# A change to a kernel

A Trainium2 kernel in Tile for eight cores. Each change is traced through the code before it is run; then its result is given, and at the end why.

## The inputs

From the reference program:

~~~python
D_MODEL = 1024
BATCH = 1
SEQ = 512
DEPTH = 1
PLE_DIM = 256
GRID_W = 64
ATTN_HEAD_DIM = 64
ATTN_HEADS = (D_MODEL // 2) // ATTN_HEAD_DIM
ATTN_KV_HEADS = ATTN_HEADS // 4
RET_HEAD_DIM = 128
RET_HEADS = (D_MODEL // 2) // RET_HEAD_DIM
ATTN_Q_W = ATTN_HEADS * ATTN_HEAD_DIM
ATTN_KV_W = ATTN_KV_HEADS * ATTN_HEAD_DIM
RET_W = RET_HEADS * RET_HEAD_DIM
IN_SPLITS = (ATTN_Q_W, ATTN_KV_W, ATTN_KV_W, RET_W, RET_W, RET_W, RET_W, D_MODEL, D_MODEL)
IN_W = ATTN_Q_W + 2 * ATTN_KV_W + 4 * RET_W + 2 * D_MODEL
D_FF = 4 * D_MODEL
Q_BLOCK = 128
RET_CHUNK = 128
ROPE_THETA = 10000.0
NORM_EPS = 1e-6
GN_EPS = 1e-5
kernel_name = "hybrid_gqa_retention_gated_encoder"
_drawn_inputs = setup_float32
def setup_float32(seed: int = 0) -> dict:
    key = jax.random.key(0)
    ks = jax.random.split(key, 20)
    f32 = jnp.float32
    def w(k, shape, fan_in):
        return jax.random.normal(k, shape, f32) * (fan_in ** -0.5)
    def gain(k, shape):
        return 1.0 + 0.05 * jax.random.normal(k, shape, f32)
    gamma0 = 1.0 - 2.0 ** (-5.0 - jnp.arange(RET_HEADS, dtype=f32))
    logit0 = jnp.log(gamma0) - jnp.log1p(-gamma0)
    decay_logit = logit0[None, None, :] + 0.05 * jax.random.normal(ks[5], (DEPTH, 2, RET_HEADS), f32)
    return {
        "x": jax.random.normal(ks[0], (BATCH, SEQ, D_MODEL), f32),
        "p": jax.random.normal(ks[1], (DEPTH, BATCH, SEQ, PLE_DIM), f32),
        "mix_norm": gain(ks[2], (DEPTH, D_MODEL)),
        "w_in": w(ks[3], (DEPTH, D_MODEL, IN_W), D_MODEL),
        "attn_q_norm": gain(ks[4], (DEPTH, ATTN_HEAD_DIM)),
        "attn_k_norm": gain(ks[6], (DEPTH, ATTN_HEAD_DIM)),
        "ret_decay_logit": decay_logit,
        "ret_norm_gain": gain(ks[7], (DEPTH, RET_W)),
        "w_attn_o": w(ks[8], (DEPTH, ATTN_Q_W, D_MODEL), ATTN_Q_W),
        "w_ret_o": w(ks[9], (DEPTH, RET_W, D_MODEL), RET_W),
        "w_out": w(ks[10], (DEPTH, D_MODEL, D_MODEL), D_MODEL),
        "mlp_norm": gain(ks[11], (DEPTH, D_MODEL)),
        "w_up": w(ks[12], (DEPTH, D_MODEL, D_FF), D_MODEL),
        "w_down": w(ks[13], (DEPTH, D_FF, D_MODEL), D_FF),
        "ple_norm": gain(ks[14], (DEPTH, D_MODEL)),
        "w_ple_gate": w(ks[15], (DEPTH, D_MODEL, D_MODEL), D_MODEL),
        "w_ple": w(ks[16], (DEPTH, PLE_DIM, D_MODEL), PLE_DIM),
        "final_norm": gain(ks[17], (D_MODEL,)),
    }
def setup_float32(seed=0):
    import zlib
    import numpy as np
    out = dict(_drawn_inputs(seed))
    spreads = {}
    factors = {'attn_q_norm': 8.0, 'attn_k_norm': 8.0, 'ret_norm_gain': 3.557, 'ple_norm': 27.29}
    for name, (base, spread) in spreads.items():
        noise = np.random.default_rng([zlib.crc32(name.encode()), seed]).standard_normal(out[name].shape)
        drawn = base * np.exp(spread * noise) if base else spread * noise
        out[name] = __import__('jax').numpy.asarray(drawn.astype(out[name].dtype))
    for name, factor in factors.items():
        out[name] = (out[name] * factor).astype(out[name].dtype)
    return out
def setup_inputs():
    return {k: jnp.asarray(v).astype(jnp.bfloat16) for k, v in setup_float32(0).items()}
~~~

## The kernel

This version passes the check below. Parts that the changes do not touch are left out, as marked.

~~~python
import ml_dtypes
import numpy as np
import concourse.bass as bass
from concourse import mybir
from concourse.kernels.custom_comms.operand import DstId, remote_transfer
from concourse.libnrt import PhysicalAddress, get_dma_mask_from_physical, logical_to_physical_core_id
G8 = [list(range(8))]
BF = mybir.dt.bfloat16
F32 = mybir.dt.float32
AF = mybir.ActivationFunctionType
ALU = mybir.AluOpType
AX = mybir.AxisListType
CORES = ("core_a", "core_b", "hbm")
def input_shard_spec():
    return {
        "p": (None, None, CORES, None),
        "w_up": (None, None, CORES),
        "w_down": (None, CORES, None),
    }
def _rope(head_dim):
    n = head_dim // 4
    freqs = (10000.0 ** (-np.arange(n, dtype=np.float32) / n)).astype(np.float32)
    row = np.repeat(np.arange(8, dtype=np.float32), 64)
    col = np.tile(np.arange(64, dtype=np.float32), 8)
    ang = np.concatenate([row[:, None] * freqs, col[:, None] * freqs], -1)
    return np.cos(ang).astype(np.float32), np.sin(ang).astype(np.float32)
def _tables():
# ... lines 28 to 42 left out
                    if it == 0:
                        sel[hf, g % 128, g // 128, p] = 1.0
    bf = ml_dtypes.bfloat16
    return (np.ascontiguousarray(ta.reshape(128, 256)), tq.reshape(256, 256).astype(bf), sel.reshape(256, 256).astype(bf), off.reshape(256, 1))
def kernel(tc, ins, outs):
    nc = tc.nc
    out = outs[0]
    ta_d, tq_d, sel_d, off_d = [nc.inline_tensor(t, name=n) for t, n in zip(_tables(), ("tab_a", "tab_q", "tab_sel", "tab_off"))]
    w_in = ins["w_in"]
    with tc.sbuf_pool(name="sb", bufs=1) as sb, tc.psum_pool(name="psp", bufs=8) as pp, \
            tc.manual_schedule(engines={mybir.EngineType.PE, mybir.EngineType.Activation, mybir.EngineType.DVE, mybir.EngineType.SP, mybir.EngineType.Pool}):
        SHARE = {"rl": "xn", "dn": "hT", "uT": "hTq", "mA": "qa", "mB": "qb", "zg0": "qn", "zg1": "dist",
                 "sm": "CT", "x1p": "ST", "yf": "junk1", "x2": "RB", "sq3": "junk0"}
        def T(shape, dt, name):
            return sb.tile(shape, dt, name=name, tag=SHARE.get(name, name))
        def PS(shape, dt, name):
            return pp.tile(shape, dt, name=name, tag="ps")
        g_rxs = [T([128, 8, 64], BF, f"g_rx{g}") for g in range(2)]
        kv_rx = T([128, 2, 512], BF, "kv_rx")
        oT_rx = T([128, 4, 64], BF, "oT_rx")
        ry_rx = T([128, 8, 32], BF, "ry_rx")
        z_rx = T([128, 4, 8, 2, 64], BF, "z_rx")
        PIECES = [(0, 2), (2, 2), (4, 2), (6, 1), (7, 1)]
        m_rx = [T([128, 8, n, 64], BF, f"m_rx{i}") for i, (_, n) in enumerate(PIECES)]
        out_rx = z_rx[:].rearrange("p a b c d -> p (a b c d)").rearrange("p (r d) -> p r d", r=8)
        shared = [t[:] for t in (kv_rx, *g_rxs, oT_rx, ry_rx, z_rx, *m_rx)]
        ones = T([128, 128], BF, "ones")
        nc.vector.memset(ones[:], 1.0)
        wz = T([128, 512], BF, "wz")
        nc.vector.memset(wz[:], 0.0)
        eps = T([128, 2], F32, "eps")
        nc.vector.memset(eps[:], 1e-6)
        ident = T([128, 128], BF, "ident")
        nc.gpsimd.affine_select(out=ident[:], in_=ones[:], compare_op=ALU.is_equal, fill=0.0, base=0,
                                pattern=[[-1, 128]], channel_multiplier=1)
        xn = T([128, 4, 1024], BF, "xn")
        gn8 = T([8, 128], BF, "gn8")
        gn16 = T([16, 128], BF, "gn16")
        nc.sync.dma_start(out=gn8[0:8, :], in_=ins["mix_norm"][0, :].rearrange("(k p) -> k p", p=128))
        for t in range(4):
            (nc.sync if t == 1 else nc.scalar).dma_start(out=xn[:, t, :], in_=ins["x"][0, t * 128:(t + 1) * 128, :])
        nc.scalar.preload_act_table_set("natural_log_exp_and_others")
        ta = T([128, 4, 2, 32], F32, "ta")
        aqk = T([128, 2, 64], BF, "aqk")
        pid = nc.sync.partition_id()
        vpid = nc.vector.partition_id()
        h = pid // 2
        hf = pid % 2
        kvh = pid // 4
        def wload(dst, col, n):
            nc.sync.dma_start(out=dst, in_=w_in[0, :, bass.ds(col, n)].rearrange("(k p) n -> p k n", p=128))
        wA = T([128, 8, 192], BF, "wA")
        wload(wA[:, :, 0:64], pid * 64, 64)
        wload(wA[:, :, 64:128], kvh * 64 + 512, 64)
        wload(wA[:, :, 128:192], kvh * 64 + 640, 64)
        nc.sync.dma_start(out=ta[:], in_=ta_d[:, :].rearrange("p (a b c) -> p a b c", a=4, b=2))
        nc.sync.dma_start(out=aqk[:, 0, :], in_=ins["attn_q_norm"][0, :].partition_broadcast(128))
        nc.sync.dma_start(out=aqk[:, 1, :], in_=ins["attn_k_norm"][0, :].partition_broadcast(128))
        dl = T([128, 2], BF, "dl")
        nc.sync.dma_start(out=dl[:], in_=ins["ret_decay_logit"][0, :, bass.ds(h, 1)].rearrange("a b -> (a b)").partition_broadcast(128))
        off = T([128, 1], F32, "off")
        nc.sync.dma_start(out=off[:], in_=off_d[bass.ds(hf * 128, 128), :])
        sel = T([128, 2, 128], BF, "sel")
        nc.sync.dma_start(out=sel[:], in_=sel_d[bass.ds(hf * 128, 128), :].rearrange("p (a b) -> p a b", a=2))
        wR = T([128, 8, 256], BF, "wR")
        wload(wR[:, :, 0:128], h * 128 + 1280, 128)
# ... lines 109 to 111 left out
        tqb = T([128, 2, 2, 64], BF, "tqb")
        nc.sync.dma_start(out=tqb[:], in_=tq_d[bass.ds(hf * 128, 128), :].rearrange("p (a b c) -> p a b c", a=2, b=2))
        wQ = T([128, 8, 256], BF, "wQ")
        wload(wQ[:, :, 0:128], h * 128 + 768, 128)
        wload(wQ[:, :, 128:256], h * 128 + 2304, 128)
        rgn = T([128, 128], BF, "rgn")
        nc.sync.dma_start(out=rgn[:], in_=ins["ret_norm_gain"][0, bass.ds(h * 128, 128)].partition_broadcast(128))
        xo = T([64, 1024], BF, "xo")
        nc.sync.dma_start(out=xo[:], in_=ins["x"][0, bass.ds(pid * 64, 64), :])
        wao = T([128, 4, 1024], BF, "wao")
        for j in range(4):
            nc.sync.dma_start(out=wao[:, j, :], in_=ins["w_attn_o"][0, :, :].rearrange("(r j p) n -> j r p n", r=8, j=4)[j])
        wro = T([128, 4, 1024], BF, "wro")
        wout = T([128, 8, 1024], BF, "wout")
        wup = T([128, 8, 512], BF, "wup")
        wdn = T([128, 4, 1024], BF, "wdn")
        wpg = T([128, 8, 1024], BF, "wpg")
        wpl = T([128, 2, 1024], BF, "wpl")
        pn = T([64, 256], BF, "pn")
        fgb = T([128, 512], BF, "fgb")
        def kload(dst, src, i, n, gate=None):
            if gate is not None:
                nc.vector.tensor_copy(out=dst[0:1, i, 0:1], in_=gate)
            nc.sync.dma_start(out=dst[:, i:i + n, :], in_=src[0, i * 128:(i + n) * 128, :].rearrange("(k p) n -> p k n", p=128))
        def load_wout(i, gate=None):
            g, hh = i // 2, i % 2
            dst = wout[:].rearrange("p (b k g) n -> p b g k n", b=2, g=2)[:, hh, g]
            if gate is not None:
                nc.vector.tensor_copy(out=dst[0:1, 0, 0:1], in_=gate)
            nc.sync.dma_start(out=dst, in_=ins["w_out"][0].rearrange("(b k g p) n -> b g p k n", b=2, g=2, p=128)[hh, g])
        for i, n in enumerate(("mlp_norm", "ple_norm")):
            nc.gpsimd.dma_start(out=gn16[i * 8:8 + i * 8, :], in_=ins[n][0, :].rearrange("(k p) -> k p", p=128))
        ident2 = T([128, 128], BF, "ident2")
        nc.gpsimd.tensor_scalar(out=ident2[:], in0=ident[:], scalar1=2.0, scalar2=None, op0=ALU.mult)
        pair = T([128, 128], F32, "pair")
        for a in range(2):
            nc.gpsimd.tensor_copy(out=pair[:, a * 64:a * 64 + 64], in_=ident[:, 0:64])
            nc.gpsimd.tensor_tensor(out=pair[:, a * 64:a * 64 + 64], in0=pair[:, a * 64:a * 64 + 64], in1=ident[:, 64:128], op=ALU.add)
        mhalf = T([128, 64], F32, "mhalf")
        nc.gpsimd.memset(mhalf[:], -0.5)
        def rsqrt_pool(dst, src, n, p=128):
            nc.gpsimd.tensor_tensor(out=dst, in0=src, in1=mhalf[0:p, 0:n], op=ALU.pow)
        def rsqrt_act(dst, src, scale):
            nc.scalar.activation(out=dst, in_=src, func=AF.Ln, scale=scale, bias=eps[:, 0:1])
            nc.scalar.activation(out=dst, in_=dst, func=AF.Exp, scale=-0.5)
        dist = T([128, 1024], F32, "dist")
        for a in range(2):
            nc.gpsimd.iota(dist[:, a * 512:a * 512 + 512].rearrange("p (b c d) -> p b c d", b=2, c=8), pattern=[[-256, 2], [64, 8], [1, 32]], base=-32 * a,
                           channel_multiplier=-1, allow_small_or_imprecise_dtypes=True)
        vv = T([128, 4, 65], BF, "vv")
        nc.gpsimd.memset(vv[:, :, 64:65], 1.0)
        qkT = T([65, 2, 512], BF, "qkT")
        nc.gpsimd.memset(qkT[64:65, 1, :], 1.0)
        def warm(n):
            pw = PS([128, 512], F32, "warm_ps")
            for i in range(n):
                nc.tensor.matmul(pw[:], ones[:], wz[:], start=True, stop=True)
        warm(7)
        with tc.collective(replica_groups=G8, shared_outs=shared, sems=5 + 4 + len(PIECES) + 4) as cc:
            sems = list(cc.sems)
            def send(dst, src, **kw):
                s = sems.pop(0)
                inc = cc.remote_dma_broadcast_einops(dst, src, remote_sem=s, **kw)
                cc.wait_inc(s, inc, acquire=[dst])
            def share2(dst, src):
                sem = sems.pop(0)
                for arm in tc.SwitchCoreId([mybir.EngineType.Pool], n=512):
                    rank = arm.logical % 8
                    transfers = []
                    for i, r in enumerate((rank, rank ^ 1)):
                        to = logical_to_physical_core_id(arm.logical - rank + r, arm.node_id_4, trn_type="TRN2")
                        pa = PhysicalAddress.from_phys(to)
                        mask = get_dma_mask_from_physical(arm.pa.phys, to)
                        mask = sum(1 << e for e in [e for e in range(16) if mask >> e & 1][i * 8:i * 8 + 8])
                        transfers.append(remote_transfer(dst_ids=[DstId(rid=pa.rid, pnc=pa.pnc)], dma_engine_mask=mask, remote_sem=sem.sem,
                                                         src=src, dst=dst[:, rank % 2]))
                    cc.remote_dma_fused(transfers)
                cc.wait_inc(sem, 16, acquire=[dst])
            QUARTER = [(slice(c * 64, c * 64 + 64), slice(e * 256, e * 256 + 256)) for e in range(2) for c in range(2)]
            def gather0(dst, src):
                four = [sems.pop(0) for _ in range(4)]
                for arm in tc.SwitchCoreId([mybir.EngineType.Pool], n=512):
                    rank = arm.logical % 8
# ... lines 195 to 197 left out
                    mask = sum(1 << e for e in [e for e in range(16) if mask >> e & 1][:8])
                    for i, sem in enumerate(four):
                        c2, ch = QUARTER[i]
                        cc.remote_dma(dst[c2, rank, ch], src[c2, ch], remote_sem=sem, pid=pa.pnc, routing_id=pa.rid, dma_engine_mask=mask)
                    if rank == 0:
                        for i, sem in enumerate(four):
                            c2, ch = QUARTER[i]
                            cc.wait_inc(sem, 64, acquire=[dst[c2, :, ch]])
            gf = T([128, 24], F32, "gf")
            gps = PS([128, 8], BF, "gps")
# ... lines 208 to 213 left out
            def sq_act(t):
                nc.scalar.activation(out=junk[0][:], in_=xn[:, t, :], func=AF.Square, accum_out=ss1[:, t:t + 1])
            def sq_dve(t):
                nc.vector.scalar_tensor_tensor(out=junk[1][:], in0=xn[:, t, :], scalar=1.0, in1=xn[:, t, :], op0=ALU.mult,
                                               op1=ALU.mult, accum_out=ss1[:, t:t + 1])
            def xT(kt):
                ps = PS([128, 512], BF, "xT_ps")
                for t in range(4):
                    nc.tensor.transpose(ps[:, t * 128:(t + 1) * 128], xn[:, t, kt * 128:(kt + 1) * 128], ident[:])
                if kt % 3 == 0:
                    nc.scalar.activation(out=hT[:, kt, :], in_=ps[:], func=AF.Copy, scale=gf[:, kt:kt + 1])
                else:
                    nc.vector.tensor_scalar(out=hT[:, kt, :], in0=ps[:], scalar1=gf[:, kt:kt + 1], scalar2=None, op0=ALU.mult)
            warm(4)
            sq_act(0)
            sq_dve(1)
# ... lines 230 to 233 left out
            rsqrt_act(rstd1[:], ss1[:], 1.0 / 1024)
            warm(2)
            CT = T([128, 4, 2, 64], F32, "CT")
            ST = T([128, 4, 2, 64], F32, "ST")
            def tabA():
                for i in range(2):
                    g1 = aqk[:, i, 0:32].unsqueeze(1).broadcast_to([128, 4, 32])
                    g2 = aqk[:, i, 32:64].unsqueeze(1).broadcast_to([128, 4, 32])
                    nc.vector.tensor_tensor(out=CT[:, :, i, 0:32], in0=ta[:, :, 0, :], in1=g1, op=ALU.mult)
                    nc.gpsimd.tensor_tensor(out=CT[:, :, i, 32:64], in0=ta[:, :, 0, :], in1=g2, op=ALU.mult)
                    nc.vector.scalar_tensor_tensor(out=ST[:, :, i, 0:32], in0=ta[:, :, 1, :], scalar=-1.0, in1=g2, op0=ALU.mult, op1=ALU.mult)
                    nc.gpsimd.tensor_tensor(out=ST[:, :, i, 32:64], in0=ta[:, :, 1, :], in1=g1, op=ALU.mult)
            sqj = T([128, 4, 2, 64], F32, "sqj")
            ssq = T([128, 4, 2], F32, "ssq")
# ... lines 248 to 253 left out
            def projA(t):
                ps = psA[t]
                for kt in range(8):
                    nc.tensor.matmul(ps[:], hT[:, kt, t * 128:(t + 1) * 128], wA[:, kt, :], start=(kt == 0), stop=(kt == 7))
            def statA(t):
                nc.scalar.activation(out=sqj[:, t], in_=psA[t][:, 0:128].rearrange("p (a d) -> p a d", a=2), func=AF.Square, scale=rstd1[:, t:t + 1])
            def sumA(hh):
                s2 = slice(hh * 2, hh * 2 + 2)
                nc.vector.tensor_reduce(out=ssq[:, s2], in_=sqj[:, s2], axis=AX.X, op=ALU.add)
            def normA(hh):
                s2 = slice(hh * 2, hh * 2 + 2)
                rsqrt_act(rqk[:, s2], ssq[:, s2], 1.0 / 64)
                nc.vector.tensor_tensor(out=rqk[:, s2], in0=rqk[:, s2], in1=rstd1[:, s2].unsqueeze(2).broadcast_to([128, 2, 2]), op=ALU.mult)
                for t in (hh * 2, hh * 2 + 1):
                    nc.vector.tensor_tensor(out=qn[:, t], in0=psA[t][:, 0:128].rearrange("p (a d) -> p a d", a=2),
                                            in1=rqk[:, t].unsqueeze(2).broadcast_to([128, 2, 64]), op=ALU.mult)
            def evacV(t):
                nc.scalar.activation(out=vv[:, t, 0:64], in_=psA[t][:, 128:192], func=AF.Copy, scale=rstd1[:, t:t + 1])
            def ropeA(hh):
                s2 = slice(hh * 2, hh * 2 + 2)
                nc.vector.tensor_tensor(out=qa[:, s2], in0=qn[:, s2], in1=CT[:, s2], op=ALU.mult)
                nc.vector.tensor_tensor(out=qb[:, s2, :, 0:32], in0=qn[:, s2, :, 32:64], in1=ST[:, s2, :, 0:32], op=ALU.mult)
                nc.vector.tensor_tensor(out=qb[:, s2, :, 32:64], in0=qn[:, s2, :, 0:32], in1=ST[:, s2, :, 32:64], op=ALU.mult)
                nc.vector.tensor_tensor(out=qr[:, s2], in0=qa[:, s2], in1=qb[:, s2], op=ALU.add)
            def transA(hh):
                pt = PS([64, 2, 256], BF, "qkT_ps")
                for t2 in range(2):
                    t = hh * 2 + t2
                    for a in range(2):
                        nc.tensor.transpose(pt[:, a, t2 * 128:(t2 + 1) * 128], qr[:, t, a, :], ident[:])
                nc.vector.tensor_copy(out=qkT[0:64, :, hh * 256:(hh + 1) * 256], in_=pt[:])
# ... lines 285 to 289 left out
            def rope128(dst, a, b, src, tab, n):
                half = lambda ap, i: ap[:, :, i * 64:(i + 1) * 64]
                c2 = tab[:, :, 0, :].unsqueeze(2).broadcast_to([128, n, 2, 64])
                nc.vector.tensor_tensor(out=a.rearrange("p t (a d) -> p t a d", a=2), in0=src.rearrange("p t (a d) -> p t a d", a=2), in1=c2, op=ALU.mult)
# ... lines 294 to 298 left out
            def projK(it):
                ps = psK[it] = PS([128, 256], F32, "K_ps")
                for kt in range(8):
                    nc.tensor.matmul(ps[:], hTq[:, kt, it * 4:(it + 1) * 4, :].rearrange("p s r -> p (s r)"), wR[:, kt, :], start=(kt == 0), stop=(kt == 7))
            def evacK(it):
                ps = psK[it]
                r = rstdq[:, it:it + 1]
                nc.scalar.activation(out=rkf[:, it, :], in_=ps[:, 0:128], func=AF.Copy, scale=r)
                nc.scalar.activation(out=kx[:, 256 + it * 128:384 + it * 128], in_=ps[:, 128:256], func=AF.Copy, scale=r)
            def transK():
                pk = PS([128, 256], BF, "rkT_ps")
                for it in range(2):
                    nc.tensor.transpose(pk[:, it * 128:(it + 1) * 128], kr[:, it, :], ident[:])
                nc.scalar.copy(out=kx[:, 0:256], in_=pk[:])
                share2(kv_rx[:], kx[:])
            negm = T([128, 4], BF, "negm")
            PT = T([128, 4, 512], BF, "PT")
            def scoreS(t):
                ps = PS([128, 512], F32, "S_ps")
                nc.tensor.matmul(ps[:], qkT[0:64, 0, t * 128:(t + 1) * 128], qkT[0:64, 1, :], start=True, stop=True)
                nc.vector.tensor_reduce(out=negm[:, t:t + 1], in_=ps[:], axis=AX.X, op=ALU.max, negate=True)
            def rowmax(hh):
                psm = PS([1, 256], F32, "m_ps")
                for t2 in range(2):
                    t = hh * 2 + t2
                    nc.tensor.matmul(psm[:, t2 * 128:(t2 + 1) * 128], negm[:, t:t + 1], ident[:], start=True, stop=True)
                nc.scalar.copy(out=qkT[64:65, 0, hh * 256:hh * 256 + 256], in_=psm[:])
# ... lines 326 to 347 left out
            def transO():
                pst = PS([64, 512], BF, "oT_ps")
                for t in range(4):
                    nc.tensor.transpose(pst[:, t * 128:(t + 1) * 128], on[:, t, :], ident[:])
                nc.scalar.copy(out=oT[:], in_=pst[:])
                send(oT_rx[:], oT[:], rearrange="R (j p) (S f) -> S (R p) j f", sizes={"j": 4, "p": 16})
# ... lines 354 to 358 left out
            def decay_a():
                nc.scalar.activation(out=da[:], in_=dl[:], func=AF.Abs)
                nc.scalar.activation(out=da[:], in_=da[:], func=AF.Exp, scale=-1.0)
                nc.scalar.activation(out=da[:], in_=da[:], func=AF.Ln, bias=1.0)
            def decay():
                nc.vector.scalar_tensor_tensor(out=lg[:], in0=dl[:], scalar=0.0, in1=da[:], op0=ALU.min, op1=ALU.subtract)
                nc.vector.tensor_scalar(out=cst[:, 0:1], in0=off[:], scalar1=-1.0, scalar2=None, op0=ALU.mult)
                nc.vector.scalar_tensor_tensor(out=cst[:, 1:2], in0=lg[:, 0:1], scalar=-1.0, in1=lg[:, 1:2], op0=ALU.mult, op1=ALU.subtract)
                nc.vector.tensor_tensor(out=cst[:, 2:3], in0=cst[:, 0:1], in1=lg[:, 1:2], op=ALU.mult)
                nc.gpsimd.tensor_scalar(out=dw[:], in0=dist[:], scalar1=cst[:, 0:1], scalar2=cst[:, 1:2], op0=ALU.min, op1=ALU.mult)
                nc.gpsimd.tensor_scalar(out=dist[:], in0=dist[:], scalar1=lg[:, 0:1], scalar2=None, op0=ALU.mult)
            rgnh = T([128, 128], F32, "rgnh")
            def decay2():
                nc.gpsimd.tensor_tensor(out=dw[:], in0=dist[:], in1=dw[:], op=ALU.add)
            def decay_exp():
                nc.scalar.activation(out=Dm[:].rearrange("p a b -> p (a b)"), in_=dw[:], func=AF.Exp, bias=cst[:, 2:3])
            hTq = T([128, 8, 8, 32], BF, "hTq")
            vhf = vpid % 2
            def copyQ(i):
                nc.vector.tensor_copy(out=hTq[:, i * 4:(i + 1) * 4], in_=hT[:, i * 4:(i + 1) * 4, :].rearrange("p k (s r) -> p k s r", s=8)[:, :, :, bass.ds(vhf * 32, 32)])
# ... lines 379 to 382 left out
            def splitR():
                nc.vector.tensor_copy(out=rhl[:, :, 0], in_=rstd1[:])
                nc.vector.tensor_tensor(out=rhl[:, :, 1], in0=rstd1[:], in1=rhl[:, :, 0], op=ALU.subtract)
            def statQ():
                psr = PS([128, 2, 2], F32, "rq_ps")
                for it in range(2):
                    for tt in range(2):
                        nc.tensor.matmul(psr[:, it, :], sel[:, tt, :], rhl[:, it * 2 + tt, :], start=(tt == 0), stop=(tt == 1))
                nc.vector.tensor_reduce(out=rstdq[:], in_=psr[:], axis=AX.X, op=ALU.add)
            psQ = {}
            def projQ(it):
                ps = psQ[it] = PS([128, 256], F32, "Q_ps")
                for kt in range(8):
                    nc.tensor.matmul(ps[:], hTq[:, kt, it * 4:(it + 1) * 4, :].rearrange("p s r -> p (s r)"), wQ[:, kt, :], start=(kt == 0), stop=(kt == 7))
            def evacQ(it):
                ps = psQ[it]
                nc.scalar.activation(out=rqf[:, it, :], in_=ps[:, 0:128], func=AF.Copy, scale=rstdq[:, it:it + 1])
                nc.scalar.activation(out=rgf[:, it, :], in_=ps[:, 128:256], func=AF.Copy, scale=rstdq[:, it:it + 1])
# ... lines 401 to 404 left out
            def transQ():
                pq = PS([128, 256], BF, "rqT_ps")
                for it in range(2):
                    nc.tensor.transpose(pq[:, it * 128:(it + 1) * 128], qr2[:, it, :], ident[:])
                nc.vector.tensor_copy(out=rqT[:], in_=pq[:])
            RS = T([128, 4, 256], BF, "RS")
            def scoreR(j2):
                ps = PS([128, 2, 256], F32, "R_ps")
                for j in range(2):
                    jt = j2 * 2 + j
                    nc.tensor.matmul(ps[:, j, :], kv_rx[:, j2, j * 128:(j + 1) * 128], rqT[:], start=True, stop=True)
                nc.vector.tensor_tensor(out=RS[:, j2 * 2:j2 * 2 + 2, :], in0=ps[:], in1=Dm[:, j2 * 2:j2 * 2 + 2, :], op=ALU.mult)
# ... lines 417 to 425 left out
            def silu_a():
                nc.gpsimd.tensor_scalar(out=rgnh[:], in0=rgn[:], scalar1=0.5, scalar2=None, op0=ALU.mult)
                nc.gpsimd.tensor_tensor(out=rgh[:], in0=rgf[:], in1=rgnh[:].unsqueeze(1).broadcast_to([128, 2, 128]), op=ALU.mult)
            def silu_b():
                nc.scalar.activation(out=thg[:], in_=rgf[:], func=AF.Tanh, scale=0.5)
                nc.vector.scalar_tensor_tensor(out=gsl[:], in0=thg[:], scalar=1.0, in1=rgh[:], op0=ALU.add, op1=ALU.mult)
            psY = []
            def retY():
                psy = PS([128, 2, 128], F32, "y_ps")
                psY.append(psy)
                for it in range(2):
                    for jt in range(4):
                        nc.tensor.matmul(psy[:, it, :], RS[:, jt, it * 128:(it + 1) * 128], kv_rx[:, jt // 2, 256 + jt % 2 * 128:384 + jt % 2 * 128], start=(jt == 0), stop=(jt == 3))
# ... lines 439 to 447 left out
            def retN():
                psy = psY[0]
                for it in range(2):
                    nc.vector.scalar_tensor_tensor(out=ryn[:, it, :], in0=psy[:, it, :], scalar=mv[:, it, 0:1], in1=gsl[:, it, :],
                                                   op0=ALU.subtract, op1=ALU.mult)
            def retD():
                for it in range(2):
                    nc.vector.tensor_scalar(out=dgy[:, it, :], in0=ident[:], scalar1=grs[:, it:it + 1], scalar2=None, op0=ALU.mult)
            def transY():
                psyt = PS([128, 256], F32, "yT_ps")
                for it in range(2):
                    nc.tensor.matmul(psyt[:, it * 128:(it + 1) * 128], ryn[:, it, :], dgy[:, it, :], start=True, stop=True)
                nc.vector.tensor_copy(out=ryT[:], in_=psyt[:])
                send(ry_rx[:], ryT[:], rearrange="R p (S f) -> S p R f")
            dg = T([128, 4, 128], BF, "dg")
            RB = T([128, 512], F32, "RB")
            tg = T([128, 2, 512], BF, "tg")
            ev = lambda ap, g: ap.rearrange("p (a b) f -> p a b f", b=2)[:, :, g, :]
            def rowBg():
                for t in range(4):
                    nc.vector.tensor_scalar(out=dg[:, t, :], in0=ident[:], scalar1=rstd1[:, t:t + 1], scalar2=None, op0=ALU.mult)
            def rowB():
                RBp = PS([128, 512], F32, "RB_ps")
                for t in range(4):
                    nc.tensor.matmul(RBp[:, t * 128:(t + 1) * 128], ones[:], dg[:, t, :], start=True, stop=True)
                nc.scalar.copy(out=RB[:], in_=RBp[:])
            psG = [None, None]
            def sendG(g):
                send(g_rxs[g][:], tg[:, g, :], rearrange="R p (S f) -> S p R f")
            def projG(g, half):
                if half == 0:
                    psG[g] = PS([128, 512], F32, "G_ps")
                ps = psG[g]
                for kt in range(half * 4, half * 4 + 4):
                    nc.tensor.matmul(ps[:], wG[:, kt, g * 128:(g + 1) * 128], hT[:, kt, :], start=(kt == 0), stop=(kt == 7))
            zgs = [T([128, 512], F32, f"zg{g}") for g in range(2)]
            def gateZ(g):
                nc.vector.tensor_tensor(out=zgs[g][:], in0=psG[g][:], in1=RB[:], op=ALU.mult)
            def gateT(g):
                nc.scalar.activation(out=tg[:, g, :], in_=zgs[g][:], func=AF.Tanh, scale=0.5)
                sendG(g)
            def gps2():
                gp = PS([128, 16], BF, "gps2")
                nc.tensor.transpose(gp[:], gn16[:], ident[0:16, 0:16])
                nc.vector.tensor_copy(out=gf[:, 8:24], in_=gp[:])
            copyQ(0)
            copyQ(1)
# ... lines 495 to 527 left out
            rope128(kr[:], ka[:], kb[:], rkf[:], tqb[:], 2)
            kload(wro, ins["w_ret_o"], 0, 2, kr[0:1, 1, 0:1])
            projQ(0)
            scoreS(0)
# ... lines 532 to 534 left out
            transK()
            kload(wro, ins["w_ret_o"], 2, 2, kx[0:1, 0:1])
            for i in range(3):
                load_wout(i)
            kload(wup, ins["w_up"], 0, 4)
            scoreS(3)
            evacQ(0)
# ... lines 542 to 565 left out
            retD()
            transY()
            transO()
            gateZ(1)
            gateT(1)
            pxo = PS([128, 8, 64], BF, "xoT_ps")
            for kt in range(8):
                nc.tensor.transpose(pxo[:, kt, :], xo[:, kt * 128:(kt + 1) * 128], ident[0:64, 0:64])
            warm(3)
            xoT = T([128, 8, 64], BF, "xoT")
            nc.scalar.copy(out=xoT[:], in_=pxo[:])
            mg = T([128, 8, 64], BF, "mg")
            mA = T([128, 8, 64], F32, "mA")
            mB = T([128, 2, 4, 64], F32, "mB")
            pr = [PS([128, 4, 64], F32, f"Br_ps{i}") for i in range(2)]
            pa = [PS([128, 4, 64], F32, f"Ba_ps{i}") for i in range(2)]
            load_wout(3, ryT[0:1, 0:1])
            kload(wup, ins["w_up"], 4, 4)
            warm(3)
            for g in range(2):
                for m4 in range(4):
                    m = m4 * 2 + g
                    for kt in range(4):
                        nc.tensor.matmul(pr[g][:, m4, :], wro[:, kt, m * 128:(m + 1) * 128],
                                         ry_rx[:, kt * 2:kt * 2 + 2, :].rearrange("p a r -> p (a r)"), start=(kt == 0), stop=(kt == 3))
                for m4 in range(4):
                    m = m4 * 2 + g
                    for kt in range(4):
                        nc.tensor.matmul(pa[g][:, m4, :], wao[:, kt, m * 128:(m + 1) * 128], oT_rx[:, kt, :], start=(kt == 0), stop=(kt == 3))
                nc.vector.scalar_tensor_tensor(out=mB[:, g], in0=g_rxs[g][:, 4:8], scalar=1.0, in1=pr[g][:], op0=ALU.add, op1=ALU.mult)
                nc.vector.scalar_tensor_tensor(out=ev(mA[:], g), in0=g_rxs[g][:, 0:4], scalar=1.0, in1=pa[g][:], op0=ALU.add, op1=ALU.mult)
                nc.vector.tensor_tensor(out=ev(mg[:], g), in0=ev(mA[:], g), in1=mB[:, g], op=ALU.add)
            gh = T([128, 8], F32, "gh")
            nc.vector.tensor_scalar(out=gh[:], in0=gf[:, 8:16], scalar1=0.5, scalar2=None, op0=ALU.mult)
            pc = [PS([128, 2, 64], F32, f"C_ps{i}") for i in range(4)]
            z = T([128, 8, 64], BF, "z")
            x1 = T([128, 8, 64], F32, "x1")
            sq1 = T([128, 8, 64], BF, "sq1")
            for m in range(8):
                nc.tensor.matmul(pc[m // 2][:, m % 2, :], ident2[:], xoT[:, m, :], start=(m % 2 == 0), stop=False)
            for k4 in range(2):
                for m in range(8):
                    for kt in range(k4, 8, 2):
                        nc.tensor.matmul(pc[m // 2][:, m % 2, :], wout[:, kt, m * 128:(m + 1) * 128], mg[:, kt, :], start=False, stop=(kt == 7 and m % 2 == 1))
                    if k4 == 1 and m % 2 == 1:
                        i = m // 2
                        nc.vector.tensor_tensor(out=z[:, m - 1:m + 1, :], in0=pc[i][:], in1=gh[:, m - 1:m + 1].unsqueeze(2).broadcast_to([128, 2, 64]), op=ALU.mult)
                        send(z_rx[:, i], z[:, i * 2:i * 2 + 2], repeat="R p k f -> S p R k f")
            for i in range(4):
                sl = slice(i * 2, i * 2 + 2)
                nc.scalar.activation(out=sq1[:, sl], in_=pc[i][:], func=AF.Square, scale=0.5)
                nc.scalar.mul(out=x1[:, sl], in_=pc[i][:], mul=0.5)
            nc.sync.dma_start(out=pn[:], in_=ins["p"][0, 0, :, :])
            for i in range(2):
                kload(wdn, ins["w_down"], i * 2, 2, z[0:1, 7, 0:1])
            for i in range(2):
                nc.sync.dma_start(out=fgb[i * 64:(i + 1) * 64, :], in_=ins["final_norm"][i * 512:(i + 1) * 512].partition_broadcast(64))
            for i in range(4):
                kload(wpg, ins["w_ple_gate"], i * 2, 2, z[0:1, 7, 0:1])
            kload(wpl, ins["w_ple"], 0, 2, z[0:1, 7, 0:1])
            r1sq = T([128, 64], F32, "r1sq")
            def stat1():
                ps1 = PS([128, 64], F32, "ss1_ps")
                for kt in range(8):
                    nc.tensor.matmul(ps1[:], ones[:], sq1[:, kt, :], start=(kt == 0), stop=(kt == 7))
                nc.vector.tensor_scalar(out=r1sq[:], in0=ps1[:], scalar1=1.0 / 1024, scalar2=1e-6, op0=ALU.mult, op1=ALU.add)
                nc.vector.reciprocal(out=r1sq[:], in_=r1sq[:])
            pu = [PS([128, 512], F32, f"u_ps{d}") for d in range(4)]
            uT = T([128, 4, 512], BF, "uT")
            rl = T([128, 4, 512], F32, "rl")
            def up(i, d):
                for k2 in range(2):
                    kt = i * 2 + k2
                    nc.tensor.matmul(pu[d][:].rearrange("p (r f) -> p r f", r=8), wup[:, kt, d * 128:(d + 1) * 128], z_rx[:, i, :, k2, :],
                                     start=(kt == 0), stop=(kt == 7))
            def relu2(d):
                nc.scalar.activation(out=rl[:, d, :], in_=pu[d][:], func=AF.Relu)
                nc.vector.tensor_tensor(out=uT[:, d, :], in0=rl[:, d, :], in1=rl[:, d, :], op=ALU.mult)
            warm(4)
            for i in range(2):
                for d in range(4):
                    up(i, d)
                if i == 0:
                    stat1()
            for d in range(4):
                up(2, d)
                up(3, d)
                relu2(d)
            for kt in range(8):
                nc.vector.tensor_scalar(out=wpg[:, kt, :], in0=wpg[:, kt, :], scalar1=gf[:, 16 + kt:17 + kt], scalar2=None, op0=ALU.mult)
            z2 = T([128, 8, 64], BF, "z2")
            sq2 = T([128, 8, 64], BF, "sq2")
            sm = T([128, 8, 64], F32, "sm")
            x1p = T([128, 8, 64], F32, "x1p")
            dn = T([128, 8, 512], BF, "dn")
            psD = [None] * 8
            def down(m, ds):
                if psD[m] is None:
                    psD[m] = PS([128, 512], F32, "d_ps")
                ps = psD[m]
                for d in ds:
                    nc.tensor.matmul(ps[:], wdn[:, d, m * 128:(m + 1) * 128], uT[:, d, :], start=(d == 0), stop=(d == 3))
                if ds[-1] == 3:
                    nc.scalar.copy(out=dn[:, m, :], in_=ps[:])
            def sendD(i):
                m0, n = PIECES[i]
                send(m_rx[i][:], dn[:, m0:m0 + n, :], rearrange="R p m (S f) -> S p R m f")
            pe_ = PS([128, 8, 64], F32, "E_ps")
            ps2 = PS([64, 1], F32, "ss2_ps")
            def reduce(i):
                m0, n = PIECES[i]
                sl = slice(m0, m0 + n)
                r1b = r1sq[:].unsqueeze(1).broadcast_to([128, n, 64])
                if i < 3:
                    nc.vector.tensor_reduce(out=sm[:, sl], in_=m_rx[i][:].rearrange("p r m f -> p m f r"), axis=AX.X, op=ALU.add)
                    nc.vector.tensor_tensor(out=sm[:, sl], in0=sm[:, sl], in1=r1b, op=ALU.mult)
                else:
                    ps = PS([128, n, 64], F32, "rs_ps")
                    for r in range(8):
                        nc.tensor.matmul(ps[:], ident[:], m_rx[i][:, r], start=(r == 0), stop=(r == 7))
                    nc.vector.tensor_tensor(out=sm[:, sl], in0=ps[:], in1=r1b, op=ALU.mult)
                nc.vector.tensor_tensor(out=z2[:, sl], in0=sm[:, sl], in1=x1[:, sl], op=ALU.add)
            def reduceA(i):
                m0, n = PIECES[i]
                sl = slice(m0, m0 + n)
                nc.scalar.activation(out=sq2[:, sl], in_=z2[:, sl], func=AF.Square)
            def gateE(i):
                m0, n = PIECES[i]
                for kt in range(m0, m0 + n):
                    for m in range(8):
                        nc.tensor.matmul(pe_[:, m, :], wpg[:, kt, m * 128:(m + 1) * 128], z2[:, kt, :], start=(kt == 0 and m == 0), stop=(kt == 7 and m == 7))
            def sumE(i):
                m0, n = PIECES[i]
                for kt in range(m0, m0 + n):
                    nc.tensor.matmul(ps2[:], sq2[:, kt, :], ones[:, 0:1], start=(kt == 0), stop=(kt == 7))
            pleh = T([128, 8, 64], BF, "pleh")
            def ple():
                ppt = PS([128, 2, 64], BF, "pT_ps")
                for kt in range(2):
                    nc.tensor.transpose(ppt[:, kt, :], pn[:, kt * 128:(kt + 1) * 128], ident[0:64, 0:64])
                pT = T([128, 2, 64], BF, "pT")
                nc.scalar.copy(out=pT[:], in_=ppt[:])
                return pT
            def ple2(pT):
                ppl = PS([128, 8, 64], F32, "ple_ps")
                for m in range(8):
                    for kt in range(2):
                        nc.tensor.matmul(ppl[:, m, :], wpl[:, kt, m * 128:(m + 1) * 128], pT[:, kt, :], start=(kt == 0), stop=(kt == 1))
                nc.scalar.mul(out=pleh[:], in_=ppl[:], mul=0.5)
            def addP():
                nc.gpsimd.tensor_tensor(out=x1p[:], in0=x1[:], in1=pleh[:], op=ALU.add)
            ALL = (0, 1, 2, 3)
            down(0, (0, 1, 2))
            down(1, (0, 1, 2))
            down(0, (3,))
            down(1, (3,))
            sendD(0)
            down(2, ALL)
            pT = ple()
            down(3, ALL)
            sendD(1)
            reduce(0)
            down(4, ALL)
            down(5, ALL)
            sendD(2)
            reduceA(0)
            reduce(1)
            ple2(pT)
            down(6, ALL)
            sendD(3)
            reduceA(1)
            down(7, ALL)
            sendD(4)
            addP()
            fg32 = T([128, 512], BF, "fg32")
            nc.gpsimd.tensor_scalar(out=fg32[:], in0=fgb[:], scalar1=32.0, scalar2=None, op0=ALU.mult)
            reduce(2)
            reduceA(2)
            gateE(0)
            gateE(1)
            sumE(0)
            reduce(3)
            reduceA(3)
            sumE(1)
            sumE(2)
            reduce(4)
            reduceA(4)
            gateE(2)
            gateE(3)
            sumE(3)
            sumE(4)
            gateE(4)
            r2 = T([64, 1], F32, "r2")
            ms2 = T([64, 1], F32, "ms2")
            ms3 = T([128, 1], F32, "ms3")
            nc.vector.tensor_scalar(out=ms2[:], in0=ps2[:], scalar1=1024e-6, scalar2=None, op0=ALU.add)
            rsqrt_pool(r2[:], ms2[:], 1, 64)
            x2 = T([128, 4, 2, 64], BF, "x2")
            nc.vector.tensor_tensor(out=x2[:].rearrange("p a b f -> p b a f"), in0=sm[:].rearrange("p (b a) f -> p b a f", b=2),
                                    in1=x1p[:].rearrange("p (b a) f -> p b a f", b=2), op=ALU.add)
            dg2 = T([64, 64], BF, "dg2")
            nc.vector.tensor_scalar(out=dg2[:], in0=ident[0:64, 0:64], scalar1=r2[:, 0:1], scalar2=None, op0=ALU.mult)
            psb = PS([128, 64], F32, "r2b_ps")
            nc.tensor.matmul(psb[:], ones[0:64, :], dg2[:], start=True, stop=True)
            esb = T([128, 8, 64], F32, "esb")
            nc.scalar.copy(out=esb[:], in_=pe_[:])
            pout = [PS([128, 2, 128], F32, f"out_ps{i}") for i in range(2)]
            for kt in range(4):
                nc.tensor.matmul(pout[kt // 2][:, kt % 2, :], x2[:, kt].rearrange("p a b -> p (a b)"), ident[:], start=(kt % 2 == 0), stop=False)
            gt = T([128, 8, 64], F32, "gt")
            gth = T([128, 8, 64], BF, "gth")
            gp = T([128, 4, 2, 64], BF, "gp")
            for hh in range(2):
                s4 = slice(hh * 4, hh * 4 + 4)
                nc.vector.tensor_tensor(out=gt[:, s4], in0=esb[:, s4], in1=psb[:].unsqueeze(1).broadcast_to([128, 4, 64]), op=ALU.mult)
                nc.scalar.activation(out=gth[:, s4], in_=gt[:, s4], func=AF.Tanh, scale=16.0)
            for hh in range(2):
                s4 = slice(hh * 4, hh * 4 + 4)
                nc.vector.tensor_tensor(out=gp[:, :, hh, :], in0=gth[:, s4], in1=pleh[:, s4], op=ALU.mult)
            warm(3)
            for kt in range(4):
                nc.tensor.matmul(pout[kt // 2][:, kt % 2, :], gp[:, kt].rearrange("p a b -> p (a b)"), ident[:], start=False, stop=(kt % 2 == 1))
            r3 = T([128, 1], F32, "r3")
            ss3 = T([128, 2], F32, "ss3")
            sq3 = T([128, 2, 256], F32, "sq3")
            yf = T([128, 2, 256], F32, "yf")
            outn = T([128, 512], BF, "outn")
            ps3 = PS([128, 1], F32, "ss3_ps")
            po = [pout[e][:].rearrange("p a b -> p (a b)") for e in range(2)]
            nc.scalar.activation(out=sq3[:, 0], in_=po[0], func=AF.Square, accum_out=ss3[:, 0:1])
            nc.scalar.activation(out=sq3[:, 1], in_=po[1], func=AF.Square, accum_out=ss3[:, 1:2])
            for e in range(2):
                nc.tensor.matmul(ps3[:], pair[:], ss3[:, e:e + 1], start=(e == 0), stop=(e == 1))
            nc.vector.tensor_tensor(out=yf[:, 0], in0=po[0], in1=fg32[:, 0:256], op=ALU.mult)
            nc.vector.tensor_scalar(out=ms3[:], in0=ps3[:], scalar1=1024e-6, scalar2=None, op0=ALU.add)
            rsqrt_pool(r3[:], ms3[:], 1)
            nc.vector.tensor_tensor(out=yf[:, 1], in0=po[1], in1=fg32[:, 256:512], op=ALU.mult)
            nc.vector.tensor_scalar(out=outn[:, 0:256], in0=yf[:, 0], scalar1=r3[:, 0:1], scalar2=None, op0=ALU.mult)
            nc.scalar.activation(out=outn[:, 256:512], in_=yf[:, 1], func=AF.Copy, scale=r3[:, 0:1])
            gather0(out_rx, outn[:])
            for i, (c2, ch) in enumerate(QUARTER):
                (nc.scalar if i == 1 else nc.sync).dma_start(out=out[0, :, i % 2 * 512 + i // 2 * 256:i % 2 * 512 + i // 2 * 256 + 256].rearrange("(r p) d -> p r d", p=64), in_=out_rx[c2, :, ch])
~~~

## The check

Each version is built for the chip and then run in the instruction-level simulator with its race detector on. The run must end, and the outputs must be finite and agree with the reference within bounds. A version can fail by a data race, a semaphore race, a deadlock, NaN or inf, wrong values, a read of memory that it has not written, or a refusal by the build. The simulator fills memory that was never written with NaN and refuses most reads of bytes that still belong to an earlier tile. Tile gives a tile its slot at its first write; tiles of one tag take their slots in the order in which the code first writes them, while other ready work may be reordered; a deadlock over slots is found when the kernel is built.

## Change 1, to the kernel above

~~~diff
--- before.py
+++ after.py
@@ -52,7 +52,7 @@
     with tc.sbuf_pool(name="sb", bufs=1) as sb, tc.psum_pool(name="psp", bufs=8) as pp, \
             tc.manual_schedule(engines={mybir.EngineType.PE, mybir.EngineType.Activation, mybir.EngineType.DVE, mybir.EngineType.SP, mybir.EngineType.Pool}):
         SHARE = {"rl": "xn", "dn": "hT", "uT": "hTq", "mA": "qa", "mB": "qb", "zg0": "qn", "zg1": "dist",
-                 "sm": "CT", "x1p": "ST", "yf": "junk1", "x2": "RB", "sq3": "junk0"}
+                 "sm": "CT", "x1p": "ST", "yf": "junk1", "x2": "RB", "sq3": "junk0", "esb": "dw", "gt": "dist", "fg32": "rgf", "outn": "thg", "gp": "gsl"}
         def T(shape, dt, name):
             return sb.tile(shape, dt, name=name, tag=SHARE.get(name, name))
         def PS(shape, dt, name):
@@ -61,17 +61,20 @@
         kv_rx = T([128, 2, 512], BF, "kv_rx")
         oT_rx = T([128, 4, 64], BF, "oT_rx")
         ry_rx = T([128, 8, 32], BF, "ry_rx")
-        z_rx = T([128, 4, 8, 2, 64], BF, "z_rx")
+        ZP = [(0, 1), (1, 1), (2, 2), (4, 2), (6, 2)]
+        z_rx = [T([128, 8, n, 64], BF, f"z_rx{i}") for i, (_, n) in enumerate(ZP)]
+        ZK = [(i, j) for i, (_, n) in enumerate(ZP) for j in range(n)]
         PIECES = [(0, 2), (2, 2), (4, 2), (6, 1), (7, 1)]
         m_rx = [T([128, 8, n, 64], BF, f"m_rx{i}") for i, (_, n) in enumerate(PIECES)]
-        out_rx = z_rx[:].rearrange("p a b c d -> p (a b c d)").rearrange("p (r d) -> p r d", r=8)
-        shared = [t[:] for t in (kv_rx, *g_rxs, oT_rx, ry_rx, z_rx, *m_rx)]
+        out_rx = T([128, 8, 512], BF, "out_rx")[:]
+        shared = [t[:] for t in (kv_rx, *g_rxs, oT_rx, ry_rx, *z_rx, *m_rx)] + [out_rx]
         ones = T([128, 128], BF, "ones")
         nc.vector.memset(ones[:], 1.0)
         wz = T([128, 512], BF, "wz")
         nc.vector.memset(wz[:], 0.0)
         eps = T([128, 2], F32, "eps")
         nc.vector.memset(eps[:], 1e-6)
+        nc.vector.memset(out_rx, 0.0)
         ident = T([128, 128], BF, "ident")
         nc.gpsimd.affine_select(out=ident[:], in_=ones[:], compare_op=ALU.is_equal, fill=0.0, base=0,
                                 pattern=[[-1, 128]], channel_multiplier=1)
@@ -128,7 +131,7 @@
         wpg = T([128, 8, 1024], BF, "wpg")
         wpl = T([128, 2, 1024], BF, "wpl")
         pn = T([64, 256], BF, "pn")
-        fgb = T([128, 512], BF, "fgb")
+        fgb = T([2, 512], BF, "fgb")
         def kload(dst, src, i, n, gate=None):
             if gate is not None:
                 nc.vector.tensor_copy(out=dst[0:1, i, 0:1], in_=gate)
@@ -139,10 +142,14 @@
             if gate is not None:
                 nc.vector.tensor_copy(out=dst[0:1, 0, 0:1], in_=gate)
             nc.sync.dma_start(out=dst, in_=ins["w_out"][0].rearrange("(b k g p) n -> b g p k n", b=2, g=2, p=128)[hh, g])
+        nc.gpsimd.dma_start(out=fgb[:], in_=ins["final_norm"][:].rearrange("(c d) -> c d", c=2))
         for i, n in enumerate(("mlp_norm", "ple_norm")):
             nc.gpsimd.dma_start(out=gn16[i * 8:8 + i * 8, :], in_=ins[n][0, :].rearrange("(k p) -> k p", p=128))
         ident2 = T([128, 128], BF, "ident2")
         nc.gpsimd.tensor_scalar(out=ident2[:], in0=ident[:], scalar1=2.0, scalar2=None, op0=ALU.mult)
+        half = T([2, 128], BF, "half")
+        nc.gpsimd.affine_select(out=half[:], in_=ones[0:2, :], compare_op=ALU.is_ge, fill=0.0, base=0, pattern=[[1, 128]], channel_multiplier=-64)
+        nc.gpsimd.affine_select(out=half[:], in_=half[:], compare_op=ALU.is_ge, fill=0.0, base=63, pattern=[[-1, 128]], channel_multiplier=64)
         pair = T([128, 128], F32, "pair")
         for a in range(2):
             nc.gpsimd.tensor_copy(out=pair[:, a * 64:a * 64 + 64], in_=ident[:, 0:64])
@@ -167,7 +174,7 @@
             for i in range(n):
                 nc.tensor.matmul(pw[:], ones[:], wz[:], start=True, stop=True)
         warm(7)
-        with tc.collective(replica_groups=G8, shared_outs=shared, sems=5 + 4 + len(PIECES) + 4) as cc:
+        with tc.collective(replica_groups=G8, shared_outs=shared, sems=5 + 5 + len(PIECES) + 4) as cc:
             sems = list(cc.sems)
             def send(dst, src, **kw):
                 s = sems.pop(0)
@@ -575,13 +582,15 @@
             xoT = T([128, 8, 64], BF, "xoT")
             nc.scalar.copy(out=xoT[:], in_=pxo[:])
             mg = T([128, 8, 64], BF, "mg")
-            mA = T([128, 8, 64], F32, "mA")
-            mB = T([128, 2, 4, 64], F32, "mB")
+            mA = T([128, 8, 64], BF, "mA")
+            mB = T([128, 2, 4, 64], BF, "mB")
             pr = [PS([128, 4, 64], F32, f"Br_ps{i}") for i in range(2)]
             pa = [PS([128, 4, 64], F32, f"Ba_ps{i}") for i in range(2)]
             load_wout(3, ryT[0:1, 0:1])
             kload(wup, ins["w_up"], 4, 4)
-            warm(3)
+            kload(wpl, ins["w_ple"], 0, 1)
+            nc.sync.dma_start(out=pn[:], in_=ins["p"][0, 0, :, :])
+            warm(1)
             for g in range(2):
                 for m4 in range(4):
                     m = m4 * 2 + g
@@ -610,19 +619,18 @@
                     if k4 == 1 and m % 2 == 1:
                         i = m // 2
                         nc.vector.tensor_tensor(out=z[:, m - 1:m + 1, :], in0=pc[i][:], in1=gh[:, m - 1:m + 1].unsqueeze(2).broadcast_to([128, 2, 64]), op=ALU.mult)
-                        send(z_rx[:, i], z[:, i * 2:i * 2 + 2], repeat="R p k f -> S p R k f")
+                        for j, (m0, n) in enumerate(ZP):
+                            if m0 in (m - 1, m):
+                                send(z_rx[j][:], z[:, m0:m0 + n], repeat="R p k f -> S p R k f")
             for i in range(4):
                 sl = slice(i * 2, i * 2 + 2)
                 nc.scalar.activation(out=sq1[:, sl], in_=pc[i][:], func=AF.Square, scale=0.5)
                 nc.scalar.mul(out=x1[:, sl], in_=pc[i][:], mul=0.5)
-            nc.sync.dma_start(out=pn[:], in_=ins["p"][0, 0, :, :])
             for i in range(2):
                 kload(wdn, ins["w_down"], i * 2, 2, z[0:1, 7, 0:1])
-            for i in range(2):
-                nc.sync.dma_start(out=fgb[i * 64:(i + 1) * 64, :], in_=ins["final_norm"][i * 512:(i + 1) * 512].partition_broadcast(64))
             for i in range(4):
                 kload(wpg, ins["w_ple_gate"], i * 2, 2, z[0:1, 7, 0:1])
-            kload(wpl, ins["w_ple"], 0, 2, z[0:1, 7, 0:1])
+            kload(wpl, ins["w_ple"], 1, 1, z[0:1, 7, 0:1])
             r1sq = T([128, 64], F32, "r1sq")
             def stat1():
                 ps1 = PS([128, 64], F32, "ss1_ps")
@@ -633,25 +641,26 @@
             pu = [PS([128, 512], F32, f"u_ps{d}") for d in range(4)]
             uT = T([128, 4, 512], BF, "uT")
             rl = T([128, 4, 512], F32, "rl")
-            def up(i, d):
-                for k2 in range(2):
-                    kt = i * 2 + k2
-                    nc.tensor.matmul(pu[d][:].rearrange("p (r f) -> p r f", r=8), wup[:, kt, d * 128:(d + 1) * 128], z_rx[:, i, :, k2, :],
+            def up(k2, d):
+                for kt in k2:
+                    i, j = ZK[kt]
+                    nc.tensor.matmul(pu[d][:].rearrange("p (r f) -> p r f", r=8), wup[:, kt, d * 128:(d + 1) * 128], z_rx[i][:, :, j, :],
                                      start=(kt == 0), stop=(kt == 7))
             def relu2(d):
                 nc.scalar.activation(out=rl[:, d, :], in_=pu[d][:], func=AF.Relu)
                 nc.vector.tensor_tensor(out=uT[:, d, :], in0=rl[:, d, :], in1=rl[:, d, :], op=ALU.mult)
             warm(4)
-            for i in range(2):
-                for d in range(4):
-                    up(i, d)
-                if i == 0:
-                    stat1()
             for d in range(4):
-                up(2, d)
-                up(3, d)
+                up((0,), d)
+            for d in range(4):
+                up((1,), d)
+            stat1()
+            for d in range(4):
+                up((2, 3), d)
+            for d in range(4):
+                up((4, 5, 6, 7), d)
                 relu2(d)
-            for kt in range(8):
+            def scaleG(kt):
                 nc.vector.tensor_scalar(out=wpg[:, kt, :], in0=wpg[:, kt, :], scalar1=gf[:, 16 + kt:17 + kt], scalar2=None, op0=ALU.mult)
             z2 = T([128, 8, 64], BF, "z2")
             sq2 = T([128, 8, 64], BF, "sq2")
@@ -699,6 +708,11 @@
                 for kt in range(m0, m0 + n):
                     nc.tensor.matmul(ps2[:], sq2[:, kt, :], ones[:, 0:1], start=(kt == 0), stop=(kt == 7))
             pleh = T([128, 8, 64], BF, "pleh")
+            fg32 = T([128, 512], BF, "fg32")
+            def fgain():
+                psf = PS([128, 512], F32, "fg_ps")
+                nc.tensor.matmul(psf[:], half[:], fgb[:], start=True, stop=True)
+                nc.scalar.mul(out=fg32[:], in_=psf[:], mul=32.0)
             def ple():
                 ppt = PS([128, 2, 64], BF, "pT_ps")
                 for kt in range(2):
@@ -715,6 +729,8 @@
             def addP():
                 nc.gpsimd.tensor_tensor(out=x1p[:], in0=x1[:], in1=pleh[:], op=ALU.add)
             ALL = (0, 1, 2, 3)
+            for kt in range(6):
+                scaleG(kt)
             down(0, (0, 1, 2))
             down(1, (0, 1, 2))
             down(0, (3,))
@@ -725,20 +741,21 @@
             down(3, ALL)
             sendD(1)
             reduce(0)
+            fgain()
             down(4, ALL)
             down(5, ALL)
             sendD(2)
             reduceA(0)
             reduce(1)
+            scaleG(6)
+            scaleG(7)
             ple2(pT)
             down(6, ALL)
             sendD(3)
-            reduceA(1)
             down(7, ALL)
             sendD(4)
+            reduceA(1)
             addP()
-            fg32 = T([128, 512], BF, "fg32")
-            nc.gpsimd.tensor_scalar(out=fg32[:], in0=fgb[:], scalar1=32.0, scalar2=None, op0=ALU.mult)
             reduce(2)
             reduceA(2)
             gateE(0)
@@ -755,6 +772,7 @@
             sumE(3)
             sumE(4)
             gateE(4)
+            warm(1)
             r2 = T([64, 1], F32, "r2")
             ms2 = T([64, 1], F32, "ms2")
             ms3 = T([128, 1], F32, "ms3")
~~~

### Trace

1. Hunks in order.
   - SHARE gains `esb`→`dw`, `gt`→`dist`, `fg32`→`rgf`, `outn`→`thg`, `gp`→`gsl`.
   - `z_rx` becomes five tiles by `ZP`, and `ZK` is the index map. `out_rx` becomes its own tile, zeroed on DVE.
   - `fgb` becomes [2,512], loaded on the Pool queue. `half` [2,128] is built on Pool.
   - `sems` becomes 5+5+5+4.
   - `mA` and `mB` become BF. The `pn` load and half of `wpl` move earlier, and `warm(3)` becomes `warm(1)`.
   - z sends go by `ZP`, and the up projection is regrouped.
   - `scaleG`, `fgain`, the `reduceA(1)` order and a late `warm(1)` change.

2. Semaphores. `sems.pop(0)` is called by share2 (1), sendG (2), transO (1) and transY (1), which makes 5. The z sends take 5, sendD takes 5 and gather0 takes 4. The total is 19, and the declaration gives 5+5+5+4 = 19. No increment shares a semaphore with another transfer, and the list does not run dry.

3. z sends. At m=1, `m0 in (0, 1)` matches j=0 and j=1: z[:,0:1] and z[:,1:2]. At m=3, j=2 covers z[:,2:4]. At m=5, j=3 covers 4:6, and at m=7, j=4 covers 6:8. Each runs after the tensor_tensor that writes z[:, m-1:m+1]. Source [128,n,64] from each of the eight cores R gives [128,8,n,64], the shape of `z_rx[j]`. All eight columns are sent once.

4. Up reads. ZK is (0,0),(1,0),(2,0),(2,1),(3,0),(3,1),(4,0),(4,1). For kt=0, `z_rx[0][:, :, 0, :]` is [128,8,64]; for kt=3, `z_rx[2][:, :, 1, :]` is column 2+1=3; for kt=7, `z_rx[4][:, :, 1, :]` is column 7. Each matches `wup[:, kt]`. Each pu[d] fills one bank, with start at kt=0 and stop at kt=7, in the order 0, 1, 2, 3, then 4 to 7. Other d's matmuls in between are in other banks, so no zero region is cleared by another group. Values are unchanged.

5. PSUM slots around stat1. Could `ss1_ps` wait for ever with four pc and four pu tiles live? The pc tiles are read by the DVE z product and by `nc.scalar.activation(out=sq1...)` and `nc.scalar.mul(out=x1...)`, none of which needs later PE work. stat1 needs sq1 in any case, so the slots come free without PE.

6. `out_rx`. On cores other than 0, who writes it before the final DMA? gather0 names rank 0 only for its `wait_inc`, while the printed output DMAs run on every core. Formerly the bytes were the received z. Now `nc.vector.memset(out_rx, 0.0)` writes the whole [128,8,512] tile, so no NaN is read. Could the memset land after a remote write into core 0? A remote outn is computed from `m_rx` sums that include core 0's piece, which follows core 0's z, a DVE instruction queued after the memset. The Trainium skill's TensorE page gives DVE as strict FIFO. The memset also precedes `tc.collective`, which lists out_rx in shared_outs. The order holds through this chain. gather0's hidden lines only form the destination and mask.

7. The gain. The first affine_select keeps j-64c ≥ 0; the second keeps 63-j+64c ≥ 0. Row 0 is one on 0..63 and row 1 on 64..127. `matmul(psf, half, fgb)` has K=2, M=128, N=512: one bank. Partition p receives final_norm half p//64, exactly as the removed broadcast loads did. Multiplying by 32 is exact in bf16. `fgb` is written by its Pool DMA before the read, and Tile orders it. ScalarE reads PSUM and writes SBUF, which is legal. The local lambda `half` in rope128 and the parameter in projG do not rebind the kernel's name.

8. Shared tags at bufs=1.
   - `dw`: last printed read is decay_exp; esb is written at the end.
   - `dist`: dist, then zg1 (read by gateT(1)), then gt; first writes come in that order.
   - `rgf`: read by silu_a and silu_b, long before fgain.
   - `thg`: read by silu_b, before outn.
   - `gsl`: read by retN, before gp.

   Every earlier reader lies before the mixing block, so no release depends on the new tile's own writer. esb, gt and gp are first written completely before their reads; outn's two halves come from DVE and Act before gather0.

9. Space. New: out_rx 8192 B and half 256 B; z_rx stays 8192 B in total. Removed as separate tags: esb 2048, gt 2048, fg32 1024, outn 1024, gp 1024 = 7168 B. The net is +1280 B. If rgf, thg and gsl are BF tiles of 512 B, their tags grow by up to 1536 B. mA and mB shrink by 1024 B each, which helps only if qa and qb are BF. The range is roughly -768 to +2816 B. The printed tiles come to about 200 KiB against the ≈208 KiB given by the skill's SBUF page, and hidden allocations prevent a sum. This stays a residual risk without a finding.

10. Weights. `kload(wpl, ..., 0, 1)` writes wpl[:,0] from rows 0..127; the later call writes wpl[:,1] from rows 128..255, with its gate element at `dst[0:1, 1, 0:1]` overwritten by the DMA. ple2 reads both afterwards. `pn` moves earlier, still before `ple()`. scaleG covers kt 0..5 and then 6 and 7. gateE(0) to gateE(2) use up to kt=5, gateE(3) uses 6, gateE(4) uses 7, and all follow in code.

11. Queue cycles in the tail. Act runs dn3, fg32, dn4, dn5, reduceA(0), pleh, dn6, dn7, reduceA(1). reduceA(0) waits for DVE reduce(0), which waits for m_rx[0], whose senders need only dn 0 and 1. DVE's reduce(1) needs m_rx[1], sent after dn3. Neither depends on Act work queued behind reduceA(0). psf needs one slot and fg32's Act copy frees it. The late `warm(1)` comes with pe_ and ps2 held; the rs and d banks have evacuations already queued, so a slot arrives. addP still follows pleh.

12. Precision. mA and mB in BF add two roundings of about 2^-9 before mg, itself BF. `tensor_tensor` add is not a reduction, and each operand mix (BF SBUF with one PSUM input) is legal for DVE. The change in the output should be small beside existing bf16 rounding.

13. Weighing. No printed line yields a race, cycle or wrong index. The riskiest new access is the read of out_rx on cores 1 to 7, closed by `nc.vector.memset(out_rx, 0.0)`. SBUF space is the remaining doubt. The forecast is a pass.

Verdict before the run: it passes the check (chance of passing: 83 in 100).

### Result

The version passed the check.

## Why change 1 passed

A near version read memory that it had not written, or went out of bounds:

~~~text
concourse.bass_interp.WorkerFailure: Worker process crashed during simulation: 2 (exit code 1), 3 (exit code 1), 4 (exit code 1), 5 (exit code 1), 6 (exit code 1), 7 (exit code 1), 8 (exit code 1)
Worker 2 raised RuntimeError: Attempt to read data for sbuf tensor out_rx_117 (id: 21) accessed memory that's uninitialized
(The other workers' errors are in this exception's `raised`, and on stderr.)
~~~

From that version to this one:

~~~diff
--- before.py
+++ after.py
@@ -75,4 +75,5 @@
         eps = T([128, 2], F32, "eps")
         nc.vector.memset(eps[:], 1e-6)
+        nc.vector.memset(out_rx, 0.0)
         ident = T([128, 128], BF, "ident")
         nc.gpsimd.affine_select(out=ident[:], in_=ones[:], compare_op=ALU.is_equal, fill=0.0, base=0,
~~~

The place most easily broken is the new `out_rx`, a tile of its own instead of a view of `z_rx`. The printed part of `gather0` declares its waits only under `if rank == 0:`, while the closing `dma_start` calls read `out_rx[c2, :, ch]` on every core. In the kernel before the change the same lines were safe because `out_rx` was a rearranged view of `z_rx`, which every core had received in full from the z sends. With a separate tile, cores 1 to 7 get no such bytes.

The line that supplies them is `nc.vector.memset(out_rx, 0.0)`, which covers the whole [128, 8, 512] tile. The near version differs from this one only by that line. Its message says worker 2 attempted "to read data for sbuf tensor out_rx_117" that is "uninitialized", and lists workers 2 to 8 as crashed. Worker 1 is not in the list; likely it is core 0, the receiver.

The rule that decides, from the message and the check's text, is that a `dma_start` whose source holds never-written SBUF bytes is refused, on each core separately. On core 0 the memset must precede the remote writes: the senders' `outn` needs core 0's pieces in `m_rx`, which come from core 0's later DVE work. That order on a chip is not run.

The trace in hindsight. The forecast was right. Step 6 decided it: it asked who writes `out_rx` on the cores that receive nothing and closed the question with the memset, which the near version's message confirms. No step that carries the forecast is false, but three statements are wrong in detail. Step 2's "No increment shares a semaphore with another transfer" is too strong: `share2` puts both of its transfers on one semaphore, and the pushes of all senders count on one semaphore at each receiver; what holds is that no two calls share one. Step 8 says that `gt` is written completely before its reads, while the code writes and reads it by halves, each half before its own read. Step 9's "about 200 KiB" is high: the printed tiles add up to roughly 186 KiB. Rechecked: the semaphore count 5 + 5 + 5 + 4 = 19, the `ZK` map, and the space sum, 8192 + 256 - 7168 = 1280 B. Step 9 left space open because tiles are hidden; the result settles that the build found room. Step 6 relied on the left-out destination lines of `gather0` only for core 0, and step 8 relied on left-out lines for the tiles `dw`, `rgf`, `thg` and `gsl` and for the calls of `decay`, `decay_exp`, `silu_a`, `silu_b` and `retN`; the writes themselves are printed. The pass settles the slot order, and the rounding of step 12, for this input.

To carry over. When a receive buffer stops being a view of one that every core had filled, check for each core, the non-receivers included, who writes its bytes before a read that all cores execute.
